# A change to a kernel

A Trainium2 kernel in Tile. Each change is traced through the code before it is run; then its result is given, and at the end why.

## The inputs

From the reference program:

~~~python
D_MODEL = 1024
BATCH = 1
SEQ = 1024
DEPTH = 1
DEC_BATCH = 8
DEC_SEQ = 16
PAST_LEN = 512
CHUNK = 64
EPS = 1e-6
A_CHUNK = 128
A_GROUPS = 8
A_WIDTH = D_MODEL
A_GDIM = A_WIDTH // A_GROUPS
B_HEADS = 4
B_DK = 256
B_DV = 512
B_QK = B_HEADS * B_DK
B_V = B_HEADS * B_DV
ROPE_BASE = 10000.0
SPLITS = (A_WIDTH, 2 * A_WIDTH, 2 * A_WIDTH + B_QK, 2 * A_WIDTH + 2 * B_QK,
          2 * A_WIDTH + 2 * B_QK + B_V, 2 * A_WIDTH + 2 * B_QK + 2 * B_V)
IN_COLS = 2 * A_WIDTH + 2 * B_QK + 2 * B_V + 2 * D_MODEL
P_HEADS = 8
P_NKEYS = 128
P_EXPERTS = P_NKEYS * P_NKEYS
P_DKEY = 256
P_HALF = P_DKEY // 2
P_TOPK = 16
P_BLOCK = 256
kernel_name = "hybrid_sgu_retention_peer_stream_step"
_drawn_inputs = setup_inputs
def setup_inputs(seed: int = 0) -> dict:
    key = jax.random.key(seed)
    ks = jax.random.split(key, 21)
    f = jnp.float32
    nrm = lambda k, shape, scale: jax.random.normal(k, shape, f) * scale
    return {
        "x_prompt": nrm(ks[0], (BATCH, SEQ, D_MODEL), 1.0),
        "x_sample": nrm(ks[1], (DEC_BATCH, DEC_SEQ, D_MODEL), 1.0),
        "state_ret": nrm(ks[2], (DEPTH, DEC_BATCH, B_HEADS, B_DK, B_DV), 0.1),
        "w_in": nrm(ks[3], (DEPTH, D_MODEL, IN_COLS), D_MODEL ** -0.5),
        "w_s": nrm(ks[4], (DEPTH, A_GROUPS, A_CHUNK, A_CHUNK), A_CHUNK ** -0.5),
        "b_s": 1.0 + nrm(ks[5], (DEPTH, A_GROUPS, A_CHUNK), 0.02),
        "g_sgu": 1.0 + nrm(ks[6], (DEPTH, A_WIDTH), 0.02),
        "w_proj_a": nrm(ks[7], (DEPTH, A_WIDTH, D_MODEL), A_WIDTH ** -0.5),
        "w_proj_b": nrm(ks[8], (DEPTH, B_V, D_MODEL), B_V ** -0.5),
        "b_gate": nrm(ks[9], (DEPTH, 2 * D_MODEL), 0.01),
        "w_out": nrm(ks[10], (DEPTH, D_MODEL, D_MODEL), D_MODEL ** -0.5),
        "g_mix": 1.0 + nrm(ks[11], (DEPTH, D_MODEL), 0.02),
        "g_ffn": 1.0 + nrm(ks[12], (DEPTH, D_MODEL), 0.02),
        "w_query": nrm(ks[13], (DEPTH, D_MODEL, P_HEADS * P_DKEY), D_MODEL ** -0.5),
        "sub_keys_1": nrm(ks[14], (DEPTH, P_NKEYS, P_HALF), P_HALF ** -0.5),
        "sub_keys_2": nrm(ks[15], (DEPTH, P_NKEYS, P_HALF), P_HALF ** -0.5),
        "expert_u": nrm(ks[16], (DEPTH, P_EXPERTS, D_MODEL), D_MODEL ** -0.5),
        "expert_v": nrm(ks[17], (DEPTH, P_EXPERTS, D_MODEL), D_MODEL ** -0.5),
        "g_final": 1.0 + nrm(ks[18], (D_MODEL,), 0.02),
    }
def setup_inputs(seed=0):
    import zlib
    import numpy as np
    out = dict(_drawn_inputs(seed))
    spreads = {}
    factors = {'b_s': 8.0,
     'g_sgu': 2.759,
     'b_gate': 8.0,
     'g_ffn': 8.0,
     'w_query': 4.169,
     'sub_keys_1': 4.204,
     'sub_keys_2': 4.248,
     'expert_u': 4.605,
     'expert_v': 4.128,
     'g_final': 2.899}
    for name, (base, spread) in spreads.items():
        noise = np.random.default_rng([zlib.crc32(name.encode()), seed]).standard_normal(out[name].shape)
        drawn = base * np.exp(spread * noise) if base else spread * noise
        out[name] = __import__('jax').numpy.asarray(drawn.astype(out[name].dtype))
    for name, factor in factors.items():
        out[name] = (out[name] * factor).astype(out[name].dtype)
    return out
~~~

## The kernel

This version passes the check below. Parts that the changes do not touch are left out, as marked.

~~~python
from contextlib import ExitStack
from itertools import chain
import concourse.bass as bass
import concourse.tile as tile
from concourse import mybir
from concourse._compat import with_exitstack
F32 = mybir.dt.float32
F32R = mybir.dt.float32r
BF16 = mybir.dt.bfloat16
I32 = mybir.dt.int32
U32 = mybir.dt.uint32
AF = mybir.ActivationFunctionType
OP = mybir.AluOpType
AX = mybir.AxisListType
P = 128
D = 1024
KD = D // P
NTILE = 9
HEADS, DK, DV = 4, 256, 512
PH, NKEYS, TOPK = 8, 128, 16
HK = PH * TOPK
NB, LS = 8, 16
PAST = 512
EPS = 1e-6
GAMMA = [1.0 - 2.0 ** (-5.0 - h) for h in range(HEADS)]
U_IN, U_PA, U_PB, U_OUT, U_Q, N_UNITS = 0, 80, 88, 104, 112, 128
C_GMIX, C_GSGU, C_BG, C_GFFN, C_SK1, C_SK2 = 0, 8, 16, 32, 40, 168
N_VEC = 296
K_KDP, K_EPP, K_DMP, K_TRI, K_IOTA, K_ID = 0, 4, 8, 520, 648, 776
N_CST = 904
S_KDS, S_EPS, S_DMS, S_TRS = 0, 32, 36, 548
N_SMP = 676
GROUPS = [[0, 1], [2, 3, 4, 5], [6, 7, 8]]
GATHER, DENSE = [0, 1, 2, 6, 7], [3, 4, 5, 8]
EARLY = [0, 1, 8]
TD = len(DENSE) * P
EC = 4
LT = 16
BE = 8
@with_exitstack
def step_kernel(ctx: ExitStack, tc: tile.TileContext, x, state, wall, wst, bs, rows, vec, cst, smp, cosd, sind, euv,
                eud, evd,
                y_p, y_s, st_p, st_s, sgu_s):
    nc = tc.nc
    const = ctx.enter_context(tc.tile_pool(name="const", bufs=1))
    dr = ctx.enter_context(tc.tile_pool(name="dr", bufs=1, space=bass.MemoryType.DRAM))
    peer = ctx.enter_context(tc.tile_pool(name="peer", bufs=1))
    act = ctx.enter_context(tc.tile_pool(name="act", bufs=1))
    trunk_sb, trunk_ps = ExitStack(), ExitStack()
    wp = trunk_sb.enter_context(tc.tile_pool(name="wp", bufs=2))
    gp = trunk_ps.enter_context(tc.tile_pool(name="gp", bufs=2, space=bass.MemoryType.PSUM))
    sp = trunk_ps.enter_context(tc.tile_pool(name="sp", bufs=4, space=bass.MemoryType.PSUM))
    mm, tr = nc.tensor.matmul, nc.tensor.transpose
    cs = const.tile([P, N_CST], F32, name="cs")
    nc.sync.dma_start(cs, cst)
    vc = const.tile([P, N_VEC], F32, name="vc")
    nc.sync.dma_start(vc, vec)
    ident = cs[:, K_ID:K_ID + P]
    sk = [vc[:, C_SK1:C_SK1 + P], vc[:, C_SK2:C_SK2 + P]]
    hb = const.tile([P, 16], F32, name="hb")
    nc.vector.tensor_scalar(hb, vc[:, C_BG:C_BG + 16], 0.5, None, op0=OP.mult)
    epst = const.tile([P, 1], F32, name="epst")
    nc.vector.memset(epst, EPS)
    xsp, tsp, ssp = [], [], []
    for i in range(NTILE):
        xsp.append(dr.tile([P, D], F32, name=f"xsp{i}"))
        tsp.append(dr.tile([P, D], F32, name=f"tsp{i}"))
        ssp.append(dr.tile([P, PH, 2 * P], F32, name=f"ssp{i}"))
    pdr = dr.tile([NKEYS // BE, P, TD // LT, BE * LT], F32, name="pdr")
    iota = const.tile([P, TOPK], BF16, name="iota")
    nc.scalar.mul(iota, cs[:, K_IOTA:K_IOTA + TOPK], -1.0)
    stsp = [dr.tile([P, 2, DV], F32, name=f"stsp{h}") for h in range(HEADS)]
    order = []
    for g in range(len(GROUPS)):
        for h in range(HEADS):
            for b in (8 + h, 12 + h, 16 + 2 * h, 17 + 2 * h, 24 + 2 * h, 25 + 2 * h):
# ... lines 77 to 85 left out
        order += [U_OUT + i for i in range(8)] + [U_Q + i for i in range(16)]
    per = len(order) // len(GROUPS)
    NRAW, NPART, NBK = 3, 4, 2
    GB = 4
    MIX = 3
    wst_ = {"take": 0, "load": 0, "split": 0}
    raws, parts = {}, {}
    n_raw = lambda n: 2 * GB + MIX if n < per - 2 else NRAW
    pair = None
    def load(n):
        nonlocal pair
        if n < per - 2 and n % 3 < 2:
            if n % 3 == 0:
                pair = peer.tile([P, 2, 4, 256], F32, name="gat", bufs=GB)
            t = pair[:, n % 3]
        else:
            t = wp.tile([P, 4, 256], F32, name="wraw", bufs=NRAW)
        nc.sync.dma_start(t, wall[order[n]])
        return t
    def take():
        n = wst_["take"]
        wst_["take"] += 1
        while wst_["split"] < min(n + 3, len(order)):
            s = wst_["split"]
            while wst_["load"] < min(s + n_raw(wst_["load"]), len(order)):
                l = wst_["load"]
                raws[l] = load(l)
                wst_["load"] += 1
            hi, lo = (wp.tile([P, 4, 256], F32R, name=n, bufs=NPART) for n in ("whi", "wlo"))
# ... lines 115 to 118 left out
    def products(w, a):
        return [(w[0], a[0]), (w[1], a[0]), (w[0], a[1])]
    late = []
    def store(out, src, after=2):
        late.append([after, out, src])
    def flush(all_=False):
        for e in late:
            e[0] -= 1
        while late and (all_ or late[0][0] <= 0):
            _, out, src = late.pop(0)
            nc.sync.dma_start(out, src)
    def mm_us(n):
        return n / 2400.0
    def col(t, k, T):
        return t[k // 2][:, k % 2, :T] if isinstance(t, list) else t[:, k, :T]
    def gemm_f(acts, T, base, nk=2):
        ps = gp.tile([P, 2, 512], F32, name="gps")
        for kh in range(nk):
            u, w = take()
            assert u == base + kh, (u, base, kh)
            for c in range(2):
                for k in range(4):
                    pr = products([t[:, k, c * P:(c + 1) * P] for t in w], [col(t, kh * 4 + k, T) for t in acts])
                    for j, (x, y) in enumerate(pr):
                        mm(ps[:, c, :T], x, y, start=kh == 0 and k == 0 and j == 0,
                           stop=kh == nk - 1 and k == 3 and j == len(pr) - 1)
            yield 8 * len(pr) * mm_us(T)
        return ps[:, :, :T]
    def gemm_t(acts, nt, base):
        ps = gp.tile([P, 4, 256], F32, name="gps")
        for kh in range(2):
            u, w = take()
            assert u == base + kh, (u, base, kh)
            for i in range(nt):
                last = i % 2 == 1 or i == nt - 1
                for k in range(4):
                    pr = products([t[:, k] for t in w], [t[:, kh * 4 + k, i * P:(i + 1) * P] for t in acts])
                    for j, (x, y) in enumerate(pr):
                        mm(ps[:, i], y, x, start=kh == 0 and k == 0 and j == 0 and i % 2 == 0,
                           stop=kh == 1 and k == 3 and j == len(pr) - 1 and last)
            yield 4 * nt * len(pr) * mm_us(256)
        return ps[:, :nt]
    def split(parts, src, scale=None):
        if scale is None:
            nc.scalar.copy(parts[0], src)
        else:
            nc.scalar.activation(parts[0], src, AF.Copy, scale=scale)
        if scale is None:
            nc.vector.tensor_tensor(parts[1], src, parts[0].bitcast(F32), op=OP.subtract)
        else:
            nc.vector.scalar_tensor_tensor(parts[1], src, scale, parts[0].bitcast(F32), op0=OP.mult, op1=OP.subtract)
    def sumsq(src, dst):
        junk = gp.tile([P, D], F32, name="gps")
        nc.scalar.activation(junk, src, AF.Square, accum_out=dst)
    def rstd_of(r, ssq, n, bias):
        nc.scalar.activation(r, ssq, AF.Sqrt, scale=1.0 / n, bias=bias)
        nc.vector.reciprocal(r, r)
    def pair_tiles(pool, T, tag, k=KD):
        return [pool.tile([P, k, T], F32R, name=f"{tag}{j}", tag=f"{tag}{j}") for j in range(2)]
    hTs = {}
    def front(gi, pl):
        tl = GROUPS[gi]
        nt = len(tl)
        xt = pl.tile([P, nt, D], F32, name="xt")
        ss = pl.tile([P, 4], F32, name="fss")
        junk = pl.tile([P, D], BF16, name="fjunk")
        for i, t in enumerate(tl):
            nc.sync.dma_start(xt[:, i], x[t])
        yield
        for i in range(nt):
            nc.scalar.activation(junk, xt[:, i], AF.Square, accum_out=ss[:, i:i + 1])
            rstd_of(ss[:, i:i + 1], ss[:, i:i + 1], D, epst)
            nc.scalar.activation(xt[:, i], xt[:, i], AF.Copy, scale=ss[:, i:i + 1])
            if i % 2:
                yield
        hT = hTs[gi] = pair_tiles(act, nt * P, "h")
        for k in range(KD):
            ps = sp.tile([P, 512], F32, name="sps")
            for i in range(nt):
                tr(ps[:, i * P:(i + 1) * P], xt[:, i, k * P:(k + 1) * P], ident)
            split([t[:, k] for t in hT], ps[:, :nt * P], vc[:, C_GMIX + k:C_GMIX + k + 1])
            if k % 2:
                yield
    def trunk(gi):
        tl = GROUPS[gi]
        nt = len(tl)
        T = nt * P
        sample = tl[0] == 0
        if gi == 0:
            with tc.tile_pool(name="p0", bufs=1) as pl:
                for _ in front(0, pl):
                    pass
        hT = hTs[gi]
        with tc.tile_pool(name="pm", bufs=1) as pm:
            pb = pm.tile([P, KD, T], F32, name="pb")
            with tc.tile_pool(name="p1", bufs=1) as pl:
                yield from retention(pl, tl, nt, T, sample, hT, pb)
            with tc.tile_pool(name="p2", bufs=1) as pl:
                mT = yield from gating(pl, tl, nt, T, sample, hT, pb)
        with tc.tile_pool(name="p3", bufs=1) as py:
            tT = pair_tiles(py, T, "y")
            rs = py.tile([P, 4], F32, name="rs")
            with tc.tile_pool(name="p4", bufs=1) as pl:
                unit = yield from project(pl, tl, nt, T, mT, tT, rs)
                flush(True)
            with tc.tile_pool(name="p5", bufs=1) as pl:
                yield from query(gi, pl, tl, nt, T, tT, rs, unit)
                flush(True)
    NSB, SBA = 10, 4
    def retention(pl, tl, nt, T, sample, hT, pb):
        cosT = pl.tile([P, T], F32, name="cosT")
        sinT = pl.tile([P, T], F32, name="sinT")
        nc.sync.dma_start(cosT, cosd[:, tl[0] * P:tl[0] * P + T])
        nc.sync.dma_start(sinT, sind[:, tl[0] * P:tl[0] * P + T])
        cos2 = cosT[:, None, :].to_broadcast([P, 2, T])
        sin2 = sinT[:, None, :].to_broadcast([P, 2, T])
        if sample:
            cm = pl.tile([P, S_TRS], F32, name="cm")
            nc.sync.dma_start(cm, smp[:, :S_TRS])
            Sbs = {}
            def load_state(n):
                for m in range(n if n > SBA - 1 else 0, min(n + 1, HEADS * NB * 2)):
                    Sbs[m] = pl.tile([P, DV], F32, name="Sb", bufs=NSB)
                    j, c = divmod(m, 2)
                    nc.sync.dma_start(Sbs[m], state[j % NB, j // NB, c * P:(c + 1) * P])
            load_state(SBA - 1)
            qm = pl.tile([P, 2, NB, 2 * LS], F32, name="qm")
            nc.vector.memset(qm, 0.0)
        def rotary(ps, name):
            a = pl.tile([P, 2, T], F32, name=name)
            b = pl.tile([P, 2, T], F32, name="rot", tag="sg")
            nc.vector.tensor_tensor(a, ps, cos2, op=OP.mult)
            nc.vector.tensor_tensor(b, ps, sin2, op=OP.mult)
            nc.vector.tensor_tensor(a[:, 0], a[:, 0], b[:, 1], op=OP.subtract)
            nc.vector.tensor_tensor(a[:, 1], a[:, 1], b[:, 0], op=OP.add)
            return a
        def finish(o):
            ybT = pair_tiles(pl, T, "y", 4)
            for i in range(nt):
                ps = sp.tile([P, 4, P], F32, name="sps")
                for k in range(4):
                    tr(ps[:, k], o[:, i, k * P:(k + 1) * P], ident)
                split([t[:, :, i * P:(i + 1) * P] for t in ybT], ps)
            return ybT
        def merge_b(ybT, h, o=None):
            for cb in range(4):
                dst = pb[:, 2 * cb:2 * cb + 2]
                if h == HEADS - 1:
                    th = pl.tile([P, 2, T], F32, name="th", tag="sg")
                    ps = yield from gemm_f(hT, T, U_IN + 2 * (36 + cb))
                    for c in range(2):
                        j = 8 + 2 * cb + c
                        nc.scalar.activation(th[:, c], ps[:, c], AF.Tanh, scale=0.5, bias=hb[:, j:j + 1])
                ybT = ybT or finish(o)
                ps = yield from gemm_f(ybT, T, U_PB + 4 * cb + h, 1)
                if h == 0:
                    nc.scalar.copy(dst, ps)
                else:
                    nc.vector.tensor_tensor(dst, ps, dst, op=OP.add)
                if h == HEADS - 1:
                    nc.vector.scalar_tensor_tensor(dst, th, 1.0, dst, op0=OP.add, op1=OP.mult)
        pend = None
        for h in range(HEADS):
            ps = yield from gemm_f(hT, T, U_IN + 2 * (8 + h))
            if h:
                ybT = finish(pend)
            q = rotary(ps, "q")
            kk = rotary((yield from gemm_f(hT, T, U_IN + 2 * (12 + h))), "kk")
            v = pl.tile([P, nt, DV], F32, name="v")
            for j in range(2):
                ps = yield from gemm_t(hT, nt, U_IN + 2 * (16 + 2 * h + j))
                nc.scalar.copy(v[:, :, j * 256:(j + 1) * 256], ps)
            scs, kts = {}, {}
            def score(i):
# ... lines 293 to 295 left out
                sc = scs[i] = pl.tile([P, P], F32, name="sc", bufs=2)
                kt = kts[i] = pl.tile([P, 256], F32, name="kt", bufs=2)
                ps = sp.tile([P, 512], F32, name="sps")
                for c in range(2):
                    mm(ps[:, :P], kk[:, c, cols], q[:, c, cols], start=c == 0, stop=c == 1)
                for c in range(2):
                    tr(ps[:, P * (1 + c):P * (2 + c)], kk[:, c, cols], ident)
                dm, m0 = (cm, S_DMS + h * P) if tl[i] == 0 else (cs, K_DMP + h * P)
                nc.vector.tensor_tensor(sc, ps[:, :P], dm[:, m0:m0 + P], op=OP.mult)
                if tl[i] == 0:
                    nc.scalar.copy(kt, ps[:, P:3 * P])
                    for c in range(2):
                        qv = q[:, c, cols].rearrange("p (b a l) -> p b a l", a=2, l=LS)
                        dv = qm[:, c].rearrange("p (b a) m -> p b a m", a=2)
                        for a in range(2):
                            nc.vector.tensor_copy(dv[:, :, a, a * LS:(a + 1) * LS], qv[:, :, a])
                else:
                    nc.scalar.activation(kt, ps[:, P:3 * P], AF.Copy, scale=cs[:, K_KDP + h:K_KDP + h + 1])
            score(0)
            yield 0.6
            ss = pl.tile([P, 4], F32, name="ss", bufs=2)
            S = None
            if tl[0] > 1:
                S = pl.tile([P, 2, DV], F32, name="S")
                nc.sync.dma_start(S, stsp[h])
            for i, t in enumerate(tl):
                score(i + 1)
                sc, kt = scs.pop(i), kts.pop(i)
                cols = slice(i * P, (i + 1) * P)
                po = sp.tile([P, DV], F32, name="sps")
                if t == 0:
                    mm(po, sc, v[:, i], start=True, stop=False)
                    vs = [pl.tile([P, DV], F32R, name=f"vs{j}") for j in range(2)]
                    split(vs, v[:, i])
                    for b in range(NB):
                        c0 = S_KDS + h * NB + b
                        for c in range(2):
                            load_state(2 * (h * NB + b) + c + SBA)
                            Sb = Sbs.pop(2 * (h * NB + b) + c)
                            kb = [pl.tile([P, P], F32R, name=f"kb{j}", bufs=2) for j in range(2)]
                            split(kb, kt[:, c * P:(c + 1) * P], cm[:, c0:c0 + 1])
                            pu = sp.tile([P, DV], F32, name="sps")
                            for j, (x, y) in enumerate(products(kb, vs)):
                                mm(pu, x, y, start=j == 0, stop=j == 2)
                            r = 2 * LS * (b // 2)
                            mm(po[r:r + 2 * LS], qm[:, c, b], Sb, start=False, stop=b % 2 == 1 and c == 1)
                            nc.vector.scalar_tensor_tensor(Sb, Sb, GAMMA[h] ** LS, pu, op0=OP.mult, op1=OP.add)
                            nc.gpsimd.dma_start(st_s[b, h, c * P:(c + 1) * P], Sb)
                        yield 3.5
                else:
                    mm(po, sc, v[:, i], start=True, stop=S is None)
                    pus = []
                    for c in range(2):
                        pu = sp.tile([P, DV], F32, name="sps")
                        mm(pu, kt[:, c * P:(c + 1) * P], v[:, i], start=True, stop=True)
                        pus.append(pu)
                    if S is not None:
                        for c in range(2):
                            mm(po, q[:, c, cols], S[:, c], start=False, stop=c == 1)
# ... lines 355 to 357 left out
                    else:
                        S = pl.tile([P, 2, DV], F32, name="S")
# ... lines 360 to 363 left out
                nc.scalar.activation(po, po, AF.Square, accum_out=ss[:, i:i + 1])
            if tl[-1] == NTILE - 1:
                store(st_p[h].rearrange("(c p) v -> p c v", p=P), S)
            elif S is not None:
                store(stsp[h], S)
            rr = pl.tile([P, 4], F32, name="rr", bufs=2)
            n0 = int(sample)
            if sample:
                rstd_of(rr[:, :1], ss[:, :1], DV, cm[:, S_EPS + h:S_EPS + h + 1])
            rstd_of(rr[:, n0:nt], ss[:, n0:nt], DV, cs[:, K_EPP + h:K_EPP + h + 1])
            for j in range(2):
                ps = yield from gemm_t(hT, nt, U_IN + 2 * (24 + 2 * h + j))
                sg = pl.tile([P, nt, 256], F32, name="sg", tag="sg")
                nc.scalar.activation(sg, ps, AF.Silu)
# ... lines 378 to 381 left out
            if h:
                yield from merge_b(ybT, h - 1)
        yield from merge_b(None, HEADS - 1, pend)
    def gating(pl, tl, nt, T, sample, hT, pb):
        va = []
        ylo = pl.tile([P, KD, T], F32R, name="ylo")
        segs = ([(0, 1, LS)] if sample else []) + [(int(sample), nt, P)]
        wsb = {}
        if sample:
            trs = pl.tile([P, P], F32, name="trs")
            nc.sync.dma_start(trs, smp[:, S_TRS:S_TRS + P])
            w16 = pl.tile([P, 8, LS], F32, name="w16")
            for n in range(NB):
                nc.sync.dma_start(w16[n * LS:(n + 1) * LS], wst[:, :LS, :LS].rearrange("g m n -> m g n"))
        def prefetch_ws(g):
            if g < 8:
                bsb = pl.tile([P, P], F32, name="bsb", bufs=2)
                nc.sync.dma_start(bsb, row_bcast(bs, slice(g, g + 1)))
                w = [pl.tile([P, P], F32, name=f"ws{n}", bufs=2) for n in range(len(segs))]
                nc.sync.dma_start(w[-1], wst[g])
                nc.vector.tensor_tensor(w[-1], w[-1], cs[:, K_TRI:K_TRI + P], op=OP.mult)
                if sample:
                    r16 = lambda a: a.rearrange("p (b l) -> p b l", l=LS)
                    nc.vector.tensor_tensor(r16(w[0]), r16(trs), w16[:, g, None, :].to_broadcast([P, NB, LS]),
                                            op=OP.mult)
                wsb[g] = w, bsb
        sb = pl.tile([P, nt, 4], F32, name="sb")
        junk = pl.tile([P, 2, P], BF16, name="gjunk")
        for b in range(4):
            ps = yield from gemm_t(hT, nt, U_IN + 2 * (4 + b))
            va.append(pl.tile([P, 2, nt, P], F32, name=f"va{b}", tag=f"vy{b}"))
# ... lines 413 to 417 left out
        ss = pl.tile([P, 4], F32, name="ss")
# ... lines 419 to 423 left out
        if sample:
            for j in range(2):
                cols = slice(j * 512, (j + 1) * 512)
                grow = pl.tile([P, 4, P], F32, name="grow", bufs=2)
# ... lines 428 to 433 left out
        for b in range(4):
            ups = yield from gemm_f(hT, T, U_IN + 2 * b)
            mix, taps = [], []
            for c in range(2):
                taps.append(wsb.pop(2 * b + c))
                prefetch_ws(2 * b + c + 1)
                mix.append(sp.tile([P, 512], F32, name="sps"))
# ... lines 441 to 443 left out
            yhi.append(pl.tile([P, 2, T], F32R, name=f"yhi{b}", tag=f"vy{b}"))
            for c in range(2):
                g = 2 * b + c
                uT = pl.tile([P, T], F32, name="uT", bufs=2)
                nc.scalar.activation(uT, ups[:, c], AF.Gelu_apprx_tanh)
                yt = pl.tile([P, T], F32, name="yt")
                bsb = taps[c][1]
                for i0, i1, n in segs:
                    r3 = lambda a: a[:, i0 * P:i1 * P].rearrange("p (c n) -> p c n", n=n)
                    nc.vector.scalar_tensor_tensor(r3(yt), r3(mix[c]), vc[:, C_GSGU + g:C_GSGU + g + 1],
                                                   bsb[:, None, :n].to_broadcast([P, (i1 - i0) * P // n, n]),
                                                   op0=OP.mult, op1=OP.add)
                nc.vector.tensor_tensor(uT, yt, uT, op=OP.mult)
                split((yhi[b][:, c], ylo[:, g]), uT)
                yield 0.22 * nt
        for cb in range(4):
            ps = yield from gemm_f(hT, T, U_IN + 2 * (32 + cb))
            th = []
            for c in range(2):
                j = 2 * cb + c
                th.append(pl.tile([P, T], F32, name="th", tag="uT", bufs=2))
                nc.scalar.activation(th[c], ps[:, c], AF.Tanh, scale=0.5, bias=hb[:, j:j + 1])
            if cb == 3:
                mT = pair_tiles(act, T, "h")
                for k in range(6):
                    split([t[:, k] for t in mT], pb[:, k], 0.5)
            ps = yield from gemm_f((yhi, ylo), T, U_PA + 2 * cb)
            for c in range(2):
                k = 2 * cb + c
                nc.vector.scalar_tensor_tensor(th[c], th[c], 1.0, ps[:, c], op0=OP.add, op1=OP.mult)
                nc.vector.tensor_tensor(pb[:, k], pb[:, k], th[c], op=OP.add)
                if cb == 3:
                    split([t[:, k] for t in mT], pb[:, k], 0.5)
        return mT
    def project(pl, tl, nt, T, mT, tT, rs):
        grow = pl.tile([P, D], F32, name="grow")
        nc.sync.dma_start(grow, row_bcast(rows, 1))
        x1 = pl.tile([P, nt, D], F32, name="x1")
        junk = pl.tile([P, 256], BF16, name="pjunk")
        ss = pl.tile([P, nt, 4], F32, name="ss")
        for i, t in enumerate(tl):
            nc.sync.dma_start(x1[:, i], x[t])
        def turn(b):
            for k in (2 * b, 2 * b + 1):
                ps = sp.tile([P, 512], F32, name="sps")
                for i in range(nt):
                    tr(ps[:, i * P:(i + 1) * P], x1[:, i, k * P:(k + 1) * P], ident)
                split([t[:, k] for t in tT], ps[:, :T], vc[:, C_GFFN + k:C_GFFN + k + 1])
        def squares(b):
            for i in range(nt):
                nc.scalar.activation(junk, x1[:, i, b * 256:(b + 1) * 256], AF.Square, accum_out=ss[:, i, b:b + 1])
        for b in range(4):
            unit = gemm_t(mT, nt, U_OUT + 2 * b)
            yield next(unit)
            if b:
                turn(b - 1)
                squares(b - 1)
            ps = yield from unit
            xs = x1[:, :, b * 256:(b + 1) * 256]
            nc.vector.tensor_tensor(xs, xs, ps, op=OP.add)
        unit = gemm_f(tT, T, U_Q)
        yield next(unit)
        turn(3)
# ... lines 507 to 509 left out
        for i, t in enumerate(tl):
            store(xsp[t], x1[:, i], 1)
            tt = pl.tile([P, D], F32, name="tt", bufs=2)
            nc.vector.scalar_tensor_tensor(tt, x1[:, i], rs[:, i:i + 1], grow, op0=OP.mult, op1=OP.mult)
            store(tsp[t], tt, 1)
            if i == 1:
                flush(True)
        return unit
    def query(gi, pl, tl, nt, T, tT, rs, unit):
        def scores(h, qh):
            for i, t in enumerate(tl):
                ps = sp.tile([P, 2, P], F32, name="sps")
                for c in range(2):
                    mm(ps[:, c], qh[:, c, i * P:(i + 1) * P], sk[c], start=True, stop=True)
                st = pl.tile([P, 2, P], F32, name="st", bufs=2 * nt)
                nc.scalar.activation(st, ps, AF.Copy, scale=rs[:, i:i + 1])
                st = st.rearrange("p a b -> p (a b)")
                if t in EARLY:
                    top_keys(t, h, st)
                else:
                    store(ssp[t][:, h], st, 1)
        prev = None
        ahead = front(gi + 1, pl) if gi + 1 < len(GROUPS) else iter(())
        next(ahead, None)
        for h in range(PH):
            qh = pl.tile([P, 2, T], F32, name="qh", bufs=2)
            unit = unit or gemm_f(tT, T, U_Q + 2 * h)
            nc.scalar.copy(qh, (yield from unit))
            unit = None
            if prev:
                scores(*prev)
            if h > 1:
                next(ahead, None)
            prev = (h, qh)
            yield 0.5 * nt
        scores(*prev)
        yield 0.5 * nt
        for _ in ahead:
            pass
    AHEAD, LAG = 2, 1
    PACE = [5.0]
    BOOST = [100]
    AB = 2
    EUB, RWB = 3, 4
    AA = (1, 3)
    BB = (1, 0)
    EXC = 4
    DP = 200
    ready = set()
    T_ = {}
    def top16(src, tmp, v, ix):
        nc.vector.max(v[:, :8], src)
        nc.vector.max_index(ix[:, :8], v[:, :8], src)
        nc.vector.match_replace(tmp, v[:, :8], src, -3.0e38)
        nc.vector.max(v[:, 8:], tmp)
        nc.vector.max_index(ix[:, 8:], v[:, 8:], tmp)
    early, keyed = {}, {}
    def top_keys(t, h, src):
        if t not in early:
            early[t] = (peer.tile([P, 2, PH, TOPK], F32, name="v12", bufs=2),
                        peer.tile([P, 2, PH, TOPK], BF16, name="i12", bufs=2))
        v12, i12 = early[t]
        tmp = peer.tile([P, P], F32, name="ktmp")
        iu = peer.tile([P, 2, TOPK], U32, name="iu")
        for c in range(2):
            top16(src[:, c * P:(c + 1) * P], tmp, v12[:, c, h], iu[:, c])
        nc.vector.tensor_copy(i12[:, :, h], iu)
        keyed[t] = h + 1
    def topk_units(kind, t):
        d = T_[t] = {}
        if kind == "g":
            d["idx"] = peer.tile([P, HK], I32, name="idx", bufs=2)
            d["s"] = peer.tile([P, HK], F32, name="sdot", bufs=2)
        d["w"] = peer.tile([P, HK], F32, name="w" + kind, bufs=2 if kind == "g" else 1)
        sc = {}
        def load_s(h):
            if h < PH:
                sc[h] = peer.tile([P, 2 * P], F32, name="s12", bufs=2)
                nc.sync.dma_start(sc[h], ssp[t][:, h])
        if t not in early:
            load_s(0)
            load_s(1)
            for h in range(PH):
                top_keys(t, h, sc[h])
                load_s(h + 2)
                yield 2.5
        v12, i12 = early.pop(t)
        cand = peer.tile([P, PH, 64], F32, name="cand", tag="oh")
        lo = 0
        for i0, i1, nj in ((0, 1, 16), (1, 4, 8), (4, 8, 4), (8, 16, 1)):
            ni = i1 - i0
            nc.vector.tensor_tensor(cand[:, :, lo:lo + ni * nj].rearrange("p h (i j) -> p h i j", j=nj),
                                    v12[:, 0, :, i0:i1, None].to_broadcast([P, PH, ni, nj]),
                                    v12[:, 1, :, None, :nj].to_broadcast([P, PH, ni, nj]), op=OP.add)
            lo += ni * nj
        vals = peer.tile([P, PH, TOPK], F32, name="vals")
        pos = peer.tile([P, PH, TOPK], U32, name="pos")
        for h in range(PH):
            tmp = peer.tile([P, P], F32, name="ktmp")
# ... lines 609 to 613 left out
        pf = peer.tile([P, HK], F32, name="pf", tag="ktmp")
        fi = peer.tile([P, HK], F32, name="fi", tag="s12", bufs=2)
        sh = peer.tile([P, HK], U32, name="sh")
        ij = peer.tile([P, 2, HK], BF16, name="ij", tag="pos")
# ... lines 618 to 626 left out
        m = peer.tile([P, HK], F32, name="m", tag="sh")
# ... lines 628 to 631 left out
        e = d["e"] = peer.tile([P, 2, HK], F32, name="e12")
        for c in range(2):
            for q in range(2):
                n, hh = HK // 2, PH // 2
                hs = slice(q * n, (q + 1) * n)
                oh = peer.tile([P, n, TOPK], BF16, name="oh")
# ... lines 638 to 642 left out
                yield 2.5
        if kind == "g":
            stt(m, e[:, 0], float(NKEYS), e[:, 1], op0=OP.mult, op1=OP.add)
            nc.vector.tensor_copy(d["idx"], m)
        w3 = d["w"].rearrange("p (h k) -> p h k", k=TOPK)
        sm = peer.tile([P, PH], F32, name="sm")
# ... lines 649 to 655 left out
    def dots(t, j, b):
        d = T_[t]
        nc.vector.tensor_tensor_reduce(out=b[:, :D], in0=b[:, :D], in1=d["x"], op0=OP.mult, op1=OP.add,
                                       scale=1.0, scalar=0.0, accum_out=d["s"][:, j:j + 1])
        nc.scalar.activation(d["s"][:, j:j + 1], d["s"][:, j:j + 1], AF.Gelu_apprx_tanh)
        nc.scalar.activation(d["s"][:, j:j + 1], d["s"][:, j:j + 1], AF.Copy, scale=d["w"][:, j:j + 1])
    def gathered():
        if len(queue) > AHEAD and queue[AHEAD] is not None:
            dots(*queue[AHEAD])
        if len(queue) > AHEAD + LAG:
            last = queue.pop()
            if last is not None:
                t, j, b = last
                d = T_[t]
                nc.vector.scalar_tensor_tensor(d["acc"], b[:, D:], d["s"][:, j:j + 1], d["acc"], op0=OP.mult, op1=OP.add)
                if j == HK - 1:
                    out_norm(d["acc"], peer.tile([P, 2 * D], F32, name="gat", bufs=GB), t)
                    del T_[t]
    def gather(t):
        d = T_[t]
        d["x"] = peer.tile([P, D], F32, name="tx")
        nc.sync.dma_start(d["x"], tsp[t])
        d["acc"] = peer.tile([P, D], F32, name="acc", bufs=2)
        nc.sync.dma_start(d["acc"], xsp[t])
        for j in range(HK):
            b = peer.tile([P, 2 * D], F32, name="gat", bufs=GB)
            nc.gpsimd.indirect_dma_start(out=b, out_offset=None, in_=euv,
                                         in_offset=bass.IndirectOffsetOnAxis(ap=d["idx"][:, j:j + 1], axis=0))
            queue.insert(0, (t, j, b))
            gathered()
            yield PACE[0]
    def expand(t):
        d = T_.pop(t)
        ps = sp.tile([P, 3, P], F32, name="sps")
        tr(ps[:, 0], d["e"][:, 0], ident)
        tr(ps[:, 1], d["e"][:, 1], ident)
        tr(ps[:, 2], d["w"], ident)
        eT = peer.tile([P, 4, P], F32, name="eT", tag="oh")
        nc.scalar.mul(eT[:, :2], ps[:, :2], -1.0)
        nc.scalar.copy(eT[:, 2], ps[:, 2])
        nc.scalar.mul(eT[:, 3], ps[:, 2], -1.0)
        io = cs[:, K_IOTA:K_IOTA + P]
        st = None
        def products(c, ab):
            nonlocal st
            r = c % (LT // EC)
            if r == 0:
                st = ex.tile([P, NKEYS, LT], F32, name="st")
            ps = sp.tile([P, EC, P], F32, name="sps")
            for j in range(EC):
                mm(ps[:, j], ab[:, 0, j], ab[:, 1, j], start=True, stop=True)
            nc.scalar.copy(st[:, :, EC * r:EC * (r + 1)].rearrange("p e t -> p t e"), ps)
            if r == LT // EC - 1:
                nc.gpsimd.dma_start(pdr[:, :, DENSE.index(t) * (P // LT) + c * EC // LT].rearrange("b p f -> p b f"),
                                    st.rearrange("p (b e) t -> p b (e t)", e=BE))
        last = None
        for c in range(P // EC):
            ab = ex.tile([P, 2, EC, P], F32, name="ab", bufs=AB)
            if c % BB[0] >= BB[1]:
                nc.vector.tensor_tensor(ab[:, 1], eT[:, 1, EC * c:EC * c + EC, None].to_broadcast([P, EC, P]),
                                        io[:, None, :].to_broadcast([P, EC, P]), op=OP.is_equal)
            else:
                for j in range(EC):
                    k = EC * c + j
                    nc.scalar.activation(ab[:, 1, j], io, AF.Square, scale=-1.0, bias=eT[:, 1, k:k + 1])
                nc.scalar.activation(ab[:, 1], ab[:, 1], AF.Relu, scale=-1.0, bias=1.0)
            for j in range(EC):
                k = EC * c + j
                if j % 4 in AA:
                    nc.vector.tensor_scalar(ab[:, 0, j], io, eT[:, 0, k:k + 1], eT[:, 2, k:k + 1],
                                            op0=OP.is_equal, op1=OP.mult)
                else:
                    nc.scalar.activation(ab[:, 0, j], io, AF.Square, scale=-1.0, bias=eT[:, 0, k:k + 1])
                    nc.scalar.activation(ab[:, 0, j], ab[:, 0, j], AF.Relu, scale=eT[:, 3, k:k + 1],
                                         bias=eT[:, 2, k:k + 1])
            if last:
                products(*last)
            last = c, ab
            yield EXC
        products(*last)
    def out_norm(acc, tmp, t):
        nc.sync.dma_start(tmp[:, D:], row_bcast(rows, 2))
        final_norm(acc, tmp[:, :D], tmp[:, D:], t)
    def final_norm(acc, junk, g, t):
        r = peer.tile([P, 1], F32, name="rfin", bufs=2)
        nc.scalar.activation(junk, acc, AF.Square, accum_out=r)
        rstd_of(r, r, D, epst)
        nc.vector.scalar_tensor_tensor(acc, acc, r, g, op0=OP.mult, op1=OP.mult)
        nc.sync.dma_start(y_s if t == 0 else y_p[t - 1], acc)
    expanded, staged = set(), set()
    def prepare():
        left, wait = list(GATHER), list(DENSE)
        while left or wait:
            due = next((t for t in wait if t in ready), None)
            free = left and left[0] in ready and len([1 for d in T_.values() if "idx" in d]) < 2
            late = due is not None and due in GROUPS[-1]
            if free and not late and (due is None or not staged):
                yield from topk_units("g", left[0])
                staged.add(left.pop(0))
            elif due is not None:
                for c in chain(topk_units("p", due), expand(due)):
                    yield c if not late else c / 2
                wait.remove(due)
                expanded.add(due)
            else:
                yield None
    def gather_all():
        for t in GATHER:
            while t not in staged:
                if any(queue):
                    queue.insert(0, None)
                    gathered()
                yield None
            staged.remove(t)
            yield from gather(t)
        for _ in range(AHEAD + LAG + 1):
            queue.insert(0, None)
            gathered()
            yield PACE[0]
    prep = prepare()
    lanes = [[0.0, gather_all()], [0.0, prep]]
    tm = 0.0
    def run_side(limit):
        while lanes:
            lane = min(lanes, key=lambda l: l[0])
            if lane[0] >= limit:
                return
            try:
                if len(ready) == NTILE and lane[1] is prep:
                    with tc.high_priority(BOOST[0]):
                        c = next(lane[1])
                else:
                    c = next(lane[1])
                lane[0] = limit if c is None else lane[0] + c
            except StopIteration:
                lanes.remove(lane)
    def advance(c):
        nonlocal tm
        tm += c
        flush()
        run_side(tm)
    ex_sb = ExitStack()
    for gi in range(len(GROUPS)):
        if gi == len(GROUPS) - 1:
            ex = ex_sb.enter_context(tc.tile_pool(name="ex", bufs=1))
        for c in trunk(gi):
            advance(c)
        ready.update(GROUPS[gi])
    prep = ExitStack()
    dx = prep.enter_context(tc.tile_pool(name="dx", bufs=2))
    tT = pair_tiles(act, TD, "h")
    for n, t in enumerate(DENSE):
        xt = dx.tile([P, D], F32, name="dx")
        nc.sync.dma_start(xt, tsp[t])
        for j in range(2):
            ps = sp.tile([P, 4, P], F32, name="sps")
            for k in range(4):
                tr(ps[:, k], xt[:, (4 * j + k) * P:(4 * j + k + 1) * P], ident)
            split([w[:, 4 * j:4 * j + 4, n * P:(n + 1) * P] for w in tT], ps)
    while len(expanded) < len(DENSE):
        tm += 1.0
        run_side(tm)
    prep.close()
    ex_sb.close()
    trunk_sb.close()
    trunk_ps.close()
    dq = ctx.enter_context(tc.tile_pool(name="dq", bufs=1))
    dense_sb = ExitStack()
    wp = dense_sb.enter_context(tc.tile_pool(name="dw", bufs=1))
    dp = dense_sb.enter_context(tc.tile_pool(name="dp", bufs=1))
    dps = ctx.enter_context(tc.tile_pool(name="dps", bufs=1, space=bass.MemoryType.PSUM))
    outs = [(n, j) for j in range(2) for n in range(len(DENSE))]
    held, blocked = outs[:6], outs[6:]
    res = {o: dps.tile([P, 512], F32, name=f"res{o[0]}{o[1]}") for o in held}
    oacc = {o: dq.tile([P, 512], F32, name=f"oacc{o[0]}{o[1]}") for o in blocked}
    eu, ev, G, raw = {}, {}, {}, {}
    pt = None
    def fetch(name, e):
        if e < NKEYS:
            raw[name, e] = wp.tile([P, D], F32, name="wraw", bufs=RWB)
            nc.sync.dma_start(raw[name, e], eud[e].rearrange("p k e -> p (k e)") if name == "eu" else evd[e])
    def split_u(e):
        if e < NKEYS:
            eu[e] = [wp.tile([P, D], F32R, name=n, bufs=EUB) for n in ("whi", "wlo")]
            split(eu[e], raw.pop(("eu", e)))
    def split_v(e):
        r = raw.pop(("ev", e))
        ev[e] = []
        for j in range(2):
            h = [dp.tile([P, 512], F32R, name=f"ev{j}{m}", bufs=(2, NBK + 1)[j]) for m in range(2)]
            split(h, r[:, 512 * j:512 * j + 512])
            ev[e].append(h)
    def value(ps, o, e, start, stop):
        n, j = o
        g, w = [p[:, n * P:(n + 1) * P] for p in G[e]], ev[e][j]
        pr = [(g[0], w[0]), (g[0], w[1]), (g[1], w[0])]
        for i, (x, y) in enumerate(pr):
            mm(ps, x, y, start=start and i == 0, stop=stop and i == 2)
    def block(o, es):
        ps = dps.tile([P, 512], F32, name="blk")
        for e in es:
            value(ps, o, e, e == es[0], e == es[-1])
        if es[0] == 0:
            nc.vector.tensor_copy(oacc[o], ps)
        else:
            nc.vector.tensor_tensor(oacc[o], oacc[o], ps, op=OP.add)
    us = 24 * mm_us(TD)
    todo = []
    hp = ExitStack()
    hp.enter_context(tc.high_priority(DP))
    for e in range(2):
        fetch("eu", e)
        split_u(e)
    fetch("ev", 0)
    for e in range(NKEYS + 1):
        if e < NKEYS:
            if e % BE == 0:
                pt = dp.tile([P, TD // LT, BE, LT], F32, name="pt", bufs=2)
                nc.sync.dma_start(pt.rearrange("p c e t -> p c (e t)"), pdr[e // BE])
            ps = dps.tile([P, TD], F32, name="S")
            for k in range(KD):
                w, a = [p[:, k * P:(k + 1) * P] for p in eu[e]], [p[:, k] for p in tT]
                for i, (x, y) in enumerate(((w[0], a[0]), (w[1], a[0]), (w[0], a[1]))):
                    mm(ps, x, y, start=k == 0 and i == 0, stop=k == KD - 1 and i == 2)
            del eu[e]
            split_v(e)
# ... lines 882 to 884 left out
            a = dp.tile([P, TD], F32, name="a", bufs=2)
# ... lines 886 to 888 left out
            G[e] = [dp.tile([P, TD], F32R, name=f"g{m}", bufs=NBK + 1) for m in range(2)]
            split(G[e], a)
            hp.close()
            advance(us)
            hp.enter_context(tc.high_priority(DP))
        if todo:
            block(*todo.pop())
        if e:
            for o in held:
# ... lines 898 to 911 left out
    dz = ctx.enter_context(tc.tile_pool(name="dz", bufs=len(DENSE)))
    grow = dz.tile([P, D], F32, name="grow", bufs=1)
    xts = [dz.tile([P, D], F32, name="dx") for _ in DENSE]
# ... lines 915 to 918 left out
    for n, t in enumerate(DENSE):
# ... lines 920 to 922 left out
        final_norm(xts[n], dz.tile([P, D], F32, name="djunk", bufs=2), grow, t)
# ... lines 924 to 926 left out
def row_bcast(a, r, cols=None):
    v = a[r] if cols is None else a[r, cols]
    return bass.AP(tensor=v.tensor, offset=v.offset, ap=[[0, P]] + [list(p) for p in v.ap])
# ... lines 930 to 953 left out
def units(w):
    r, c = w.shape
    return w.reshape(r // 512, 4, P, c // 256, 256).transpose(3, 0, 2, 1, 4).reshape(-1, P, 4, 256)
_OUTS = [((8, P, D), "float32"), ((P, D), "float32"), ((HEADS, DK, DV), "float32"),
         ((NB, HEADS, DK, DV), "float32"), ((P, D), "float32")]
_SHAPES = [(1, 1024, D), (NB, LS, D), (1, 1, HEADS, DK, DV), (1, NB, HEADS, DK, DV), (1, NB, LS, D)]
def kernel(**inputs):
# ... lines 961 to 964 left out
    cst, smp, cosd, sind = constants()
# ... lines 966 to 982 left out
    for name, v in ins.items():
        v = np.ascontiguousarray(v)
        arrays[f"in_{name}_dram"] = v
        args.append(nc.dram_tensor(f"in_{name}_dram", v.shape, mybir.dt.from_np(v.dtype), kind="ExternalInput").ap())
    for i, (shape, dtype) in enumerate(_OUTS):
        dt = mybir.dt.from_np(np.dtype(dtype))
        args.append(nc.dram_tensor(f"out_{i}_dram", shape, dt, kind="ExternalOutput").ap())
# ... lines 990 to 994 left out
~~~

## The check

Each version is built for the chip and then run in the instruction-level simulator with its race detector on. The run must end, and the outputs must be finite and agree with the reference within bounds. A version can fail by a data race, a semaphore race, a deadlock, NaN or inf, wrong values, a read of memory that it has not written, or a refusal by the build. The simulator fills memory that was never written with NaN and refuses most reads of bytes that still belong to an earlier tile. Tile gives a tile its slot at its first write; tiles of one tag take their slots in the order in which the code first writes them, while other ready work may be reordered; a deadlock over slots is found when the kernel is built. The race detector takes semaphore waits and drains, with what follows from them, as order. Queue order serves between TensorE's matmuls and transposes, except in the row-tile case below; on another engine it does not order a compute instruction's write after an earlier compute instruction's read, whatever the distance. It also counts as data races, when nothing orders them, two engines on one PSUM bank and 32-partition quadrant, reads included; two matmuls from different row tiles of one tiling mode into one bank and quadrant; and two Pool instructions in which different Q7 cores both read or both write the same 16 partitions, the cores being counted from each operand's start partition. A wait on an engine's compute instruction covers its earlier compute instructions. Most reads of SBUF or PSUM bytes last written under another tensor's name are refused, padding included.

## Change 1, to the kernel above

~~~diff
--- before.py
+++ after.py
@@ -31,8 +31,8 @@
 S_KDS, S_EPS, S_DMS, S_TRS = 0, 32, 36, 548
 N_SMP = 676
 GROUPS = [[0, 1], [2, 3, 4, 5], [6, 7, 8]]
-GATHER, DENSE = [0, 1, 2, 6, 7], [3, 4, 5, 8]
-EARLY = [0, 1, 8]
+GATHER, DENSE = [0, 1, 6, 7, 8], [2, 3, 4, 5]
+EARLY = [0, 1, 6]
 TD = len(DENSE) * P
 EC = 4
 LT = 16
@@ -199,6 +199,17 @@
             split([t[:, k] for t in hT], ps[:, :nt * P], vc[:, C_GMIX + k:C_GMIX + k + 1])
             if k % 2:
                 yield
+    def turn_dense(pl):
+        tT = hTs["dense"] = pair_tiles(act, TD, "h")
+        for n, t in enumerate(DENSE):
+            xt = pl.tile([P, D], F32, name="dx", bufs=2)
+            nc.sync.dma_start(xt, tsp[t])
+            yield
+            for j in range(2):
+                ps = sp.tile([P, 4, P], F32, name="sps")
+                for k in range(4):
+                    tr(ps[:, k], xt[:, (4 * j + k) * P:(4 * j + k + 1) * P], ident)
+                split([w[:, 4 * j:4 * j + 4, n * P:(n + 1) * P] for w in tT], ps)
     def trunk(gi):
         tl = GROUPS[gi]
         nt = len(tl)
@@ -228,8 +239,9 @@
     def retention(pl, tl, nt, T, sample, hT, pb):
         cosT = pl.tile([P, T], F32, name="cosT")
         sinT = pl.tile([P, T], F32, name="sinT")
-        nc.sync.dma_start(cosT, cosd[:, tl[0] * P:tl[0] * P + T])
-        nc.sync.dma_start(sinT, sind[:, tl[0] * P:tl[0] * P + T])
+        for i0, i1 in ([(0, 1)] if sample else []) + [(int(sample), nt)]:
+            for w, d in ((cosT, cosd), (sinT, sind)):
+                nc.sync.dma_start(w[:, i0 * P:i1 * P], d[:, tl[i0] * P:(tl[i0] + i1 - i0) * P])
         cos2 = cosT[:, None, :].to_broadcast([P, 2, T])
         sin2 = sinT[:, None, :].to_broadcast([P, 2, T])
         if sample:
@@ -315,7 +327,7 @@
             yield 0.6
             ss = pl.tile([P, 4], F32, name="ss", bufs=2)
             S = None
-            if tl[0] > 1:
+            if tl[-1] > nt:
                 S = pl.tile([P, 2, DV], F32, name="S")
                 nc.sync.dma_start(S, stsp[h])
             for i, t in enumerate(tl):
@@ -529,7 +541,7 @@
                 else:
                     store(ssp[t][:, h], st, 1)
         prev = None
-        ahead = front(gi + 1, pl) if gi + 1 < len(GROUPS) else iter(())
+        ahead = front(gi + 1, pl) if gi + 1 < len(GROUPS) else turn_dense(pl)
         next(ahead, None)
         for h in range(PH):
             qh = pl.tile([P, 2, T], F32, name="qh", bufs=2)
@@ -580,7 +592,9 @@
         if kind == "g":
             d["idx"] = peer.tile([P, HK], I32, name="idx", bufs=2)
             d["s"] = peer.tile([P, HK], F32, name="sdot", bufs=2)
-        d["w"] = peer.tile([P, HK], F32, name="w" + kind, bufs=2 if kind == "g" else 1)
+            d["w"] = peer.tile([P, HK], F32, name="w", bufs=2)
+        else:
+            d["w"] = peer.tile([P, HK], F32, name="wp")
         sc = {}
         def load_s(h):
             if h < PH:
@@ -747,14 +761,13 @@
         left, wait = list(GATHER), list(DENSE)
         while left or wait:
             due = next((t for t in wait if t in ready), None)
-            free = left and left[0] in ready and len([1 for d in T_.values() if "idx" in d]) < 2
+            free = left and left[0] in ready and len([1 for d in T_.values() if "s" in d]) < 2
             late = due is not None and due in GROUPS[-1]
             if free and not late and (due is None or not staged):
                 yield from topk_units("g", left[0])
                 staged.add(left.pop(0))
             elif due is not None:
-                for c in chain(topk_units("p", due), expand(due)):
-                    yield c if not late else c / 2
+                yield from chain(topk_units("p", due), expand(due))
                 wait.remove(due)
                 expanded.add(due)
             else:
@@ -801,21 +814,10 @@
         for c in trunk(gi):
             advance(c)
         ready.update(GROUPS[gi])
-    prep = ExitStack()
-    dx = prep.enter_context(tc.tile_pool(name="dx", bufs=2))
-    tT = pair_tiles(act, TD, "h")
-    for n, t in enumerate(DENSE):
-        xt = dx.tile([P, D], F32, name="dx")
-        nc.sync.dma_start(xt, tsp[t])
-        for j in range(2):
-            ps = sp.tile([P, 4, P], F32, name="sps")
-            for k in range(4):
-                tr(ps[:, k], xt[:, (4 * j + k) * P:(4 * j + k + 1) * P], ident)
-            split([w[:, 4 * j:4 * j + 4, n * P:(n + 1) * P] for w in tT], ps)
+    tT = hTs.pop("dense")
     while len(expanded) < len(DENSE):
         tm += 1.0
         run_side(tm)
-    prep.close()
     ex_sb.close()
     trunk_sb.close()
     trunk_ps.close()
~~~

### Trace

1. The diff, in order.
 - Constants: `GATHER` becomes [0,1,6,7,8], `DENSE` [2,3,4,5], `EARLY` [0,1,6]. They steer `ssp`/`tsp`/`pdr` indices and the `v12`/`i12` tags.
 - New generator `turn_dense(pl)`: tag `dx` with 2 slots in the caller's pool, tags `h0`/`h1` in `act`, tag `sps` in PSUM.
 - `retention`: the cos and sin loads run over segments.
 - `retention`: the state test becomes `tl[-1] > nt`.
 - `query`: in the last group `ahead` is `turn_dense(pl)`.
 - `topk_units`: tag `wg` becomes `w` with 2 slots; `wp` keeps one.
 - `prepare`: counts `"s" in d`; the halved cost is gone.
 - Tail: the `dx` pool, its loop, `prep = ExitStack()` and `prep.close()` go; `tT = hTs.pop("dense")` comes.

2. Constants, dense side. Is every column index consistent? `TD` stays 4*128 = 512. `expand` writes `pdr` at `DENSE.index(t) * 8 + c * EC // LT`. Tile 2 gives 0 to 7 and tile 5 gives 24 to 31, the full 32 of `TD // LT`. `turn_dense` puts tile n at columns n*P, and `value` reads `n * P:(n + 1) * P`. One list orders all three, and the final loop uses `enumerate(DENSE)`.

3. Constants, scores side. `scores` sends tile 6 to `top_keys` and stores `ssp[7]` and `ssp[8]`. `topk_units("g", 7)` finds 7 not in `early` and loads `ssp[7]`; tile 8 likewise. Both were written in all 8 heads and flushed at the latest by the `flush(True)` after `query`, before `ready.update`. Tile 6 never reads `ssp[6]`, because `if t not in early` skips it. No unwritten DRAM is read. Every tile 0 to 8 is in exactly one of the two lists, so each output row is written.

4. Two slots of `v12`/`i12`: can three be live in code order? In `query(0)` tiles 0 and 1 take both. `ready` is empty then, so the side lane takes none. During `trunk(1)`, `due` is None, since 2 to 5 are not ready, so the lane does topk 0 and then 1 (the live count goes 0, 1, 2). That is far below the trunk's length. In `trunk(2)` the lane handles 2, 3, 4, 5 one at a time, and `query(2)` adds tile 6: two live. Tile 6 is popped only once `ready` holds it; whichever of 5 or 6 is handled next, at most one other tile is in progress. The earlier layout had tile 8 in that place. No cycle over slots arises here.

5. `ktmp` and `iu` have one slot. Tile 6's `top_keys` may fall between two yields of `topk_units("p", 5)`. The first loop's `ktmp` and `iu` end inside `top_keys`. `pf` shares tag `ktmp`; its uses sit partly in left-out lines, before the one-hot loop. Before the change, tile 8's `top_keys` fell in the same `query(2)`; whether a dense `topk_units` ran beside it is not counted here.

6. Segmented loads. Group 0: (0,1) loads columns 0:128 from `tl[0]*P` = 0; (1,2) loads 128:256 from `tl[1]` = 1, up to (1+1)*128 = 256. Group 1: (0,4) loads 256:768 into 0:512. Group 2: 768:1152 into 0:384. All columns are covered with the former values.

7. The state test. Group 0: 1 > 2 is false. Group 1: 5 > 4 is true. Group 2: 8 > 3 is true. The former `tl[0] > 1` gave false, true, true. Identical.

8. `turn_dense` trips in `query(2)`. The first `next` creates `h0`/`h1` and `dx` for tile 2, issues its DMA and yields. At h=2 tile 2 is transposed and tile 3 loaded; h=3 does tile 3 and loads 4; h=4 does 4 and loads 5; h=5 does 5 and the generator ends. `next(ahead, None)` absorbs the end at h=5, 6 and 7. All four tiles are written by then, 8 k-slices each (j=0 gives 0:4, j=1 gives 4:8).

9. Do sources exist? `tsp[2..5]` are stored in `project` of group 1 and flushed by `flush(True)` there. The reads come a whole trunk later.

10. `h0`/`h1` in `act` have one slot: is the previous tenant finished? The tenant is group 2's `mT`. Its last readers are the `gemm_t(mT, ...)` units in `project`, all traced before `query` starts. `query` reads `tT` from `py` only. The `unit` handed in is `gemm_f(tT, T, U_Q)`, which does not touch `mT`. The tag already held T = 512 for group 1, so its size does not grow. The next tenant none: the dense loop reads this pair to the end, and `act` stays open.

11. Hardware legality: `tr(ps[:, k], ...)` fills one 2 KiB bank with four 128-column fp32 transposes, then `split` reads PSUM on ScalarE and VectorE, with one PSUM tensor input each. These are the removed loop's instructions unchanged. Tile orders both readers of the bank. The `sps` shape is one bank, among four slots, with 8 banks taken as before.

12. Space in the last `query`. Per partition: `st` 6 slots of 1 KiB, `qh` 2 of 3 KiB, `dx` 2 of 4 KiB, giving 20 KiB. With `y` 24 KiB and `ex` 16 KiB (`st` 8, `ab` 2 of 4) that is 60 KiB. Group 1's `query` holds `y` 32, `st` 8, `qh` 8, `xt` 12 and `fjunk` 2, giving 62 KiB with no `ex`. The new phase lies under one that fits already.

13. `w` and `wp` tags: is another `peer` tile named `w`? The printed `peer` names are gat, v12, i12, ktmp, iu, idx, sdot, s12, oh, vals, pos, sh, e12, sm, tx, acc and rfin. None collides. `"s" in d` holds for exactly the kind-g entries, as `"idx"` did.

14. `prepare` without group-2 dense tiles. `late` is always False. After group 1, `left[0]` is 6 and not ready, so `free` is False and `due` runs. `expand` needs `ex`, entered at gi == 2 before any `advance` of that group, while `ready` gets 2 to 5 only after `trunk(1)`'s last `advance`. Defined in time. The `while len(expanded) < len(DENSE)` loop still precedes the closing of `ex_sb` and `trunk_ps`, so no `expand` uses a closed `sp`. A kind-g tile taken first there sits in `staged`, then `due` follows; the loop ends.

15. `gather_all`, with a possible gap between tiles 1 and 6: `if any(queue)` pushes None until only None entries remain, each `gathered()` popping one entry. Tile 1's last entry runs `out_norm` and `del T_[1]`. Then `gather(6)` starts over a queue of None entries, which both tests in `gathered` accept. The lines that drain the lanes after the dense loop are left out.

16. The removed rebinding of `prep`. Formerly `prep = ExitStack()` made `lane[1] is prep` false once all tiles were ready; now it stays the generator, so `tc.high_priority(100)` wraps its steps after the trunk. Could priority cause a cycle or a race? It changes only which ready instruction goes first; Tile still adds every wait, and tags are first written in code order. For `v12` and `i12`, the earliest unfinished instruction in code order has its slot obtainable, per step 4. The context opens and closes around one `next`, and `hp` is closed before `advance(us)`, so the contexts nest properly. No order was carried by the removed `ExitStack` beyond the release of its own `dx` slots.

17. Weighing. No step found a fault. The riskiest new access is the dense pair written into `h0`/`h1` during `query(2)`; it is closed by `ps = yield from unit` over `gemm_t(mT, ...)` in `project`, the last read of the former tenant. The second risk is the newly effective priority boost, with some tail lines unseen. The forecast is that the version passes.

Verdict before the run: it passes the check (chance of passing: 88 in 100).

### Result

The version passed the check. It also gave the right result on a Trainium2 chip.

## Why change 1 passed

A near version deadlocked:

~~~text
DeadlockException: Deadlock detected!
Tile s12_21747 (needed by I-21748, InstDMACopy from kernel.py::602) is waiting for a slot of tag 's12' (without tag= or offset=, a tile's tag is its name) of pool 'peer' (bufs=2); all of that tag's slots are held by s12_21630, s12_21653.
Tile v12_21681 (needed by I-21685, InstMax from kernel.py::573) is waiting for a slot of tag 'v12' (without tag= or offset=, a tile's tag is its name) of pool 'peer' (bufs=2); all of that tag's slots are held by v12_21570, v12_21661.
[cut]
~~~

From that version to this one:

~~~diff
--- before.py
+++ after.py
@@ -33,5 +33,5 @@
 GROUPS = [[0, 1], [2, 3, 4, 5], [6, 7, 8]]
 GATHER, DENSE = [0, 1, 6, 7, 8], [2, 3, 4, 5]
-EARLY = [0, 1, 6, 7]
+EARLY = [0, 1, 6]
 TD = len(DENSE) * P
 EC = 4
~~~

The easiest place to break was the constant `EARLY`, against `peer.tile([P, 2, PH, TOPK], F32, name="v12", bufs=2)`. A tile in `EARLY` takes a `v12` slot at its first `top_keys` in `query` and keeps it until `early.pop(t)` and the `cand` adds in `topk_units`, which for a last-group tile come only after `ready.update`. The side lane meanwhile runs `topk_units("p", t)` on one dense tile, which holds one more slot. With `EARLY = [0, 1, 6]` the last group pins one slot, so at most two are live.

The near version's `[0, 1, 6, 7]` pins two. Its message shows `v12_21681` waiting for I-21685 (InstMax, the first write in `top16`) while `v12_21570` and `v12_21661` hold both slots. Likely these are tile 7, the dense tile in progress and tile 6. The dense tile frees its slot only after all eight heads. Its next score load, I-21748, waits for an `s12` slot, and the `top_keys` reads that free `s12_21630` and `s12_21653` likely wait for I-21685 in turn, since the one-slot tags `ktmp` and `iu` are first written in code order and tile 7's `top_keys` comes earlier.

The rule, that a tag with two slots cannot serve three overlapping tiles whose releases depend on the third, comes from the code and the message.

The trace in hindsight. The forecast was right. Step 4 decided it: it counted `v12`/`i12` holders in code order and found tile 6 plus at most one dense tile, the exact count that the near version exceeds. Step 13 is inexact: its list of printed `peer` names leaves out cand, pf, fi, ij, m and eT, which sit under other tags; none is named or tagged `w`, so its conclusion holds. Recounted: the `pdr` indices 24 to 31, the `turn_dense` trips, the 60 and 62 KiB sums, and the eight PSUM banks all hold. The pass settles step 16's doubt about the newly effective priority boost for this build and simulator run, and the chip run gave the right result too. Steps 5 and 15 leaned partly on left-out lines of `topk_units` and the tail; the result supports them. The trace named no fault.

To carry over. When a change alters which tiles compute early into a small tag and keep the result until a later phase, count the pinned tiles plus the one that interleaved work holds, in code order, against `bufs`.
